# A change to a kernel

A Trainium2 kernel in Tile for eight cores. Each change is traced through the code before it is run; then its result is given, and at the end why.

## The inputs

From the reference program:

~~~python
D_MODEL = 1024
BATCH = 1
SEQ = 1024
DEPTH = 1
CTX_LEN = 256
GRID_W = 64
HEAD_DIM = 64
GQA_HEADS = 8
GQA_KV_HEADS = 2
GQA_GROUP = GQA_HEADS // GQA_KV_HEADS
DIFF_HEADS = 4
DIFF_V_DIM = 2 * HEAD_DIM
MIX_WIDTH = GQA_HEADS * HEAD_DIM + DIFF_HEADS * DIFF_V_DIM
A_Q_COLS = GQA_HEADS * HEAD_DIM
A_KV_COLS = GQA_KV_HEADS * HEAD_DIM
B_QK_COLS = DIFF_HEADS * 2 * HEAD_DIM
B_V_COLS = DIFF_HEADS * DIFF_V_DIM
QKV_COLS = A_Q_COLS + 2 * A_KV_COLS + 2 * B_QK_COLS + B_V_COLS
Q_BLOCK = 128
ROPE_THETA = 10000.0
N_EXPERTS = 32
TOP_K = 4
D_FF = D_MODEL
SWIGLU_ALPHA = 1.702
SWIGLU_LIMIT = 7.0
EXPERT_BLOCK = 128
N_MOD = 6
EPS = 1e-6
kernel_name = 'hybrid_gqa_diffattn_moe_dit_layer'
_drawn_inputs = setup_float32
def setup_float32(seed: int = 0) -> dict:
    key = jax.random.key(0)
    ks = jax.random.split(key, 21)
    f32 = jnp.float32
    nrm = lambda k, shape, s: jax.random.normal(k, shape, f32) * s
    return {
        'x': nrm(ks[0], (BATCH, SEQ, D_MODEL), 1.0),
        'c': nrm(ks[1], (BATCH, D_MODEL), 1.0),
        'ctx': nrm(ks[2], (BATCH, CTX_LEN, D_MODEL), 1.0),
        'c_ctx': nrm(ks[3], (D_MODEL,), 1.0),
        'w_ada': nrm(ks[4], (DEPTH, D_MODEL, N_MOD * D_MODEL), 0.5 * D_MODEL ** -0.5),
        'b_ada': nrm(ks[5], (DEPTH, N_MOD * D_MODEL), 0.02),
        'g_attn': 1.0 + nrm(ks[6], (DEPTH, D_MODEL), 0.05),
        'w_qkv': nrm(ks[7], (DEPTH, D_MODEL, QKV_COLS), D_MODEL ** -0.5),
        'gqa_q_norm': 1.0 + nrm(ks[8], (DEPTH, HEAD_DIM), 0.05),
        'gqa_k_norm': 1.0 + nrm(ks[9], (DEPTH, HEAD_DIM), 0.05),
        'diff_lambda': nrm(ks[10], (DEPTH, 4, HEAD_DIM), 0.1),
        'diff_subln': 1.0 + nrm(ks[11], (DEPTH, DIFF_V_DIM), 0.05),
        'w_o': nrm(ks[12], (DEPTH, MIX_WIDTH, D_MODEL), MIX_WIDTH ** -0.5),
        'g_ffn': 1.0 + nrm(ks[13], (DEPTH, D_MODEL), 0.05),
        'w_router': nrm(ks[14], (DEPTH, D_MODEL, N_EXPERTS), D_MODEL ** -0.5),
        'b_router': nrm(ks[15], (DEPTH, N_EXPERTS), 0.01),
        'w_in': nrm(ks[16], (DEPTH, N_EXPERTS, D_MODEL, 2 * D_FF), D_MODEL ** -0.5),
        'b_in': nrm(ks[17], (DEPTH, N_EXPERTS, 2 * D_FF), 0.02),
        'w_out': nrm(ks[18], (DEPTH, N_EXPERTS, D_FF, D_MODEL), D_FF ** -0.5),
        'b_out': nrm(ks[19], (DEPTH, N_EXPERTS, D_MODEL), 0.02),
        'g_final': 1.0 + nrm(ks[20], (D_MODEL,), 0.05),
    }
def setup_float32(seed=0):
    import zlib
    import numpy as np
    out = dict(_drawn_inputs(seed))
    spreads = {}
    factors = {'g_attn': 5.981,
     'gqa_q_norm': 8.0,
     'gqa_k_norm': 8.0,
     'diff_lambda': 3.655,
     'diff_subln': 3.831,
     'b_router': 21.079,
     'b_in': 23.407,
     'b_out': 29.661,
     'g_ffn': 3.292}
    for name, (base, spread) in spreads.items():
        noise = np.random.default_rng([zlib.crc32(name.encode()), seed]).standard_normal(out[name].shape)
        drawn = base * np.exp(spread * noise) if base else spread * noise
        out[name] = __import__('jax').numpy.asarray(drawn.astype(out[name].dtype))
    for name, factor in factors.items():
        out[name] = (out[name] * factor).astype(out[name].dtype)
    return out
def setup_inputs():
    return {k: jnp.asarray(v).astype(jnp.bfloat16) for k, v in setup_float32(0).items()}
~~~

## The kernel

This version passes the check below. Parts that the changes do not touch are left out, as marked.

~~~python
import math
import numpy as np
import concourse.bass as bass
from concourse import mybir
from concourse.engine_type import EngineType
F32 = mybir.dt.float32
BF = mybir.dt.bfloat16
FR = mybir.dt.float32r
F16 = mybir.dt.float16
U32 = mybir.dt.uint32
I32 = mybir.dt.int32
ALU = mybir.AluOpType
AF = mybir.ActivationFunctionType
AX = mybir.AxisListType
GROUPS = [list(range(8))]
EPS = 1e-6
TL = 64
CAP = 128 + TL
def input_shard_spec():
    ex = ("core_a", "core_b", "hbm")
    return {
        "w_in": (None, ex, None, None),
        "b_in": (None, ex, None),
        "w_out": (None, ex, None, None),
        "b_out": (None, ex, None),
    }
def _tables():
    rows = 1024 // 64
    row = np.repeat(np.arange(rows, dtype=np.float32), 64)
    col = np.tile(np.arange(64, dtype=np.float32), rows)
    inv = 10000.0 ** (-np.arange(16, dtype=np.float32) / 16)
    ang = np.stack([row[:, None] * inv, col[:, None] * inv], axis=1).astype(np.float32)
    cos, sin = np.cos(ang), np.sin(ang)
    c = np.stack([cos, cos], axis=2).reshape(1024, 64)
    s = np.stack([-sin, sin], axis=2).reshape(1024, 64)
    f = lambda a: a.reshape(8, 128, 64).transpose(1, 0, 2).reshape(128, 512)
    return np.concatenate([f(c), f(s)], axis=1).astype(np.float32)
def _consts():
    p = np.arange(128, dtype=np.float32)[:, None]
    j = np.tile(np.arange(8, dtype=np.float32)[None, :], (128, 1))
    one = np.ones_like(p)
    h, t = p // 64, p % 64
    return np.concatenate(
        [
            np.eye(128, dtype=np.float32),
            np.tile(np.arange(1, CAP + 1, dtype=np.float32)[None, :], (128, 1)),
# ... lines 47 to 50 left out
            1024 + p,
            2 * (1152 + p % TL),
            one,
            2 * one,
            0 * one,
            (p >= TL) * 1.0,
            CAP * (j[:, 0:6]),
        ],
        axis=1,
    ).astype(np.float32)
def kernel(tc, ins, outs):
    nc = tc.nc
    V, A, P, T, S = nc.vector, nc.scalar, nc.gpsimd, nc.tensor, nc.sync
# ... lines 64 to 66 left out
    w_in, w_out = ins["w_in"][0], ins["w_out"][0]
    b_in, b_out = ins["b_in"][0], ins["b_out"][0]
    tab = nc.inline_tensor(_tables(), name="rope_tab")
    cst_d = nc.inline_tensor(_consts(), name="const_tab")
    NCST = 128 + CAP + 128 + 17 + 6 + 6
    modrow_d = nc.dram_tensor("modrow", [32, 128], F32)
    h2_d = nc.dram_tensor("h2all", [1024, 1024], BF)
    y_d = nc.dram_tensor("ypart", [1280, 1024], BF)
    with tc.sbuf_pool(name="arena", bufs=1) as ar, tc.sbuf_pool(name="sm", bufs=1) as sm, tc.sbuf_pool(
        name="wk", bufs=2
    ) as wk:
        def at(name, shape, dt, off):
            return ar.tile(shape, dt, name=name, tag=name, offset=off)
        x_sb = at("x_sb", [128, 10, 1024], BF, 0)
        xT = at("xT", [128, 8, 1280], FR, 20480)
        wx = at("wx", [128, 8, 448], FR, 61440)
        wcx = at("wcx", [128, 8, 384], FR, 75776)
        wq = at("wq", [128, 8, 448], BF, 88064)
        rows = at("rows", [128, 10, 448], F32, 95232)
        TC = at("TC", [128, 8, 2, 64], F32, 113152)
        TS = at("TS", [128, 8, 2, 64], F32, 117248)
# ... lines 88 to 90 left out
        qT = [at(f"qT{c}", [128, 1024], FR, 154272 + 4096 * c) for c in range(2)]
        kT = [at(f"kT{c}", [128, 1280], FR, 162464 + 5120 * c) for c in range(2)]
        vec = sm.tile([18, 128], BF, name="vec")
        vec2 = sm.tile([76, 128], BF, name="vec2")
        gq = sm.tile([128, 2, 64], BF, name="gq")
        idf = sm.tile([128, 128], F32, name="idf")
        xo = sm.tile([128, 1024], BF, name="xo")
        tabs = at("tabs", [128, 2, 8, 64], F32, 139776)
        cst = sm.tile([128, NCST - 128], F32, name="cst")
        dl = sm.tile([128, 4, 64], BF, name="dl")
        subg = sm.tile([128, 128], BF, name="subg")
        brt = sm.tile([128, 32], BF, name="brt")
        wrt = sm.tile([128, 8, 32], BF, name="wrt")
        idb = sm.tile([128, 128], BF, name="idb")
        idr = sm.tile([128, 128], FR, name="idr")
        idh = sm.tile([128, 128], F16, name="idh")
        trih = sm.tile([128, 128], F16, name="trih")
        onesh = sm.tile([128, 128], F16, name="onesh")
        half = sm.tile([128, 32], F32, name="half")
        zt = at("zt", [128, 1024], BF, 121344)
        warm = sm.tile([128, 1], F32, name="warm")
# ... lines 112 to 116 left out
        vcol = sm.tile([128, 76], F32, name="vcol")
        vc = sm.tile([128, 18], F32, name="vc")
        va = sm.tile([128, 10, 65], F16, name="va")
        vb = sm.tile([128, 10, 129], F16, name="vb")
        lam = sm.tile([128, 1], F32, name="lam")
        ss = sm.tile([128, 10], F32, name="ss")
        rs = sm.tile([128, 10], F32, name="rs")
        mods = sm.tile([128, 8, 5], F32, name="mods")
        m2r = sm.tile([4, 128], F32, name="m2r")
        av = sm.tile([128, 2, 8], F32, name="av")
        shh = sm.tile([128, 2, 8], F16, name="shh")
        bx = at("bx", [128, 448], F32, 123392)
        bc = at("bc", [128, 384], F32, 125184)
        s2 = sm.tile([128, 10, 2], F32, name="s2")
        r2 = sm.tile([128, 10, 2], F32, name="r2")
        mxp = sm.tile([128, 2, 8, 3], F32, name="mxp")
        mxb = sm.tile([128, 16 + 128], BF, name="mxb")
        m1x = sm.tile([128, 5], F32, name="m1x")
        def rsqrt(dst, src, n, scale):
            tmp = wk.tile([128, n], F32, name="rsq", tag=f"rsq{n}")
            V.tensor_scalar(tmp[:], src, scale, EPS, op0=ALU.mult, op1=ALU.add)
            return P.tensor_tensor(dst, tmp[:], half[:, 0:n], ALU.pow)
        pid = S.partition_id()
        kv = pid // 4
        dh = pid // 2
        wo = at("wo", [128, 8, 1024], F16, 20480)
        wor = at("wor", [128, 8, 1024], BF, 123392)
        sh2r = at("sh2r", [8, 128], F32, 61440)
        sh2c = sm.tile([128, 8], FR, name="sh2c")
        lgc = sm.tile([128, 32], F32, name="lgc")
        rowb = at("rowb", [128, 4, 1024], F32, 36864)
        boutb = at("boutb", [128, 4, 1024], BF, 53248)
        x1 = at("x1", [128, 1024], F32, 61440)
        gff = at("gff", [128, 1024], BF, 65536)
        gfi = at("gfi", [128, 1024], BF, 67584)
        chunks = {}
        def wsrc(e, kind, h):
            if kind < 2:
                return w_in[e, :, kind * 1024 + h * 512 : kind * 1024 + h * 512 + 512].rearrange("(k p) c -> p k c", p=128)
            return w_out[e, h * 512 : h * 512 + 512, :].rearrange("(k p) c -> p k c", p=128)
        def wshape(kind):
            return [128, 8, 512] if kind < 2 else [128, 4, 1024]
        wlist = [(e, kind, h) for e in range(4) for kind, h in ((0, 0), (1, 0), (0, 1), (1, 1), (2, 0), (2, 1))]
        def load_weights(i0, i1, after=None):
            for i in range(i0, i1):
                e, kind, h = wlist[i]
                chunks[wlist[i]] = at(f"wc{i}", wshape(kind), BF, 69632 + 8192 * (i % 10))
                ld = S.dma_start(out=chunks[wlist[i]][:], in_=wsrc(e, kind, h))
                if after is not None:
                    start_after(ld, after)
                    after = None
        def start_after(inst, other):
            tc.add_manual_dep(
                inst.ins,
                other.ins.name,
                mybir.DependencyInfo(mybir.DependencyClass.Sync, mybir.DependencyReason.DATA),
                reason="start",
            )
        def pool_late(*fs):
            with tc.issue_after(last_pool[0].ins):
                for f in fs:
                    f()
        last_pool = [None]
        ORDER = {EngineType.PE, EngineType.Activation, EngineType.DVE, EngineType.SP}
        with tc.manual_schedule(engines=ORDER):
            S.dma_start(out=vec[0:8, :], in_=ins["c"][0].rearrange("(a b) -> a b", b=128))
            A.dma_start(out=vec[8:16, :], in_=ins["c_ctx"][:].rearrange("(a b) -> a b", b=128))
            A.dma_start(out=idf[:], in_=cst_d[:, 0:128])
            wa1v = w_ada[:, bass.ds(pid * 256, 256)].rearrange("(k p) c -> p k c", p=128)
            S.dma_start(out=wa1[:, 0:4], in_=wa1v[:, 0:4])
# ... lines 187 to 191 left out
            def wq_load(lo, w, src):
                return S.dma_start(out=wq[:, :, lo : lo + w], in_=wqv[:, :, bass.ds(src, w)])
            wq_load(64, 64, kv * 64 + 512)
            wq_load(192, 64, pid * 64 + 1280)
# ... lines 196 to 213 left out
            def pt_(name, shape, dt, tag):
                k = turn[tag] = turn.get(tag, -1) + 1
                bk = banks[tag]
                return pp.tile(shape, dt, name=f"{name}_{tag}{k}", tag=f"{name}_{tag}{k}", offset=2048 * bk[k % len(bk)])
# ... lines 218 to 220 left out
            e1 = sm.tile([128, 16], F32, name="e1")
# ... lines 222 to 224 left out
            sf = sm.tile([128, 2, 8], F32, name="sf")
            V.tensor_tensor(sf[:].rearrange("p v k -> p (v k)"), vc[:, 0:16], e1[:], ALU.mult)
            sc4 = sm.tile([128, 8, 4], BF, name="sc4")
# ... lines 228 to 235 left out
            m1s = sm.tile([128, 2, 4], F32, name="m1s")
# ... lines 237 to 271 left out
            def xpose(t):
                tp = pt_("tp", [128, 8, 128], BF, "tp")
                for k in range(8):
                    T.transpose(tp[:, k, :], x_sb[:, t, k * 128 : k * 128 + 128], idb[:])
                (V.tensor_copy if t in (1, 4, 8) else A.copy)(xT[:, :, t * 128 : t * 128 + 128], tp[:])
# ... lines 277 to 283 left out
            md = sm.tile([128, 16, 2], F32, name="md")
# ... lines 285 to 289 left out
            rsqrt(rs[:], ss[:], 10, 1.0 / 1024)
            def bias(v, bt, c0):
                bp = pt_("bp", [128, 448], F32, "mm")
                for k in range(8):
                    T.matmul(
                        bp[:, 0 : 448 - c0],
                        shh[:, v, k : k + 1].to_broadcast([128, 128]),
                        wq[:, k, c0:448],
                        start=k == 0,
                        stop=k == 7,
                    )
                V.tensor_copy(bt[:], bp[:, 0 : 448 - c0]) if v else A.copy(bt[:], bp[:, 0 : 448 - c0])
# ... lines 302 to 331 left out
            def heads_t(t0, t1, chs, tag="tq"):
                n = t1 - t0
                for ch in chs:
                    tq = pt_("tq", [128, 512], F32, tag)
                    for j in range(n):
                        T.matmul(tq[0:64, j * 128 : j * 128 + 128], qk[:, t0 + j, ch, :], idr[:], start=True, stop=True)
                    off = (t0 if ch % 2 else t0 - 2) * 128
                    dst = (kT if ch % 2 else qT)[ch // 2]
                    A.copy(dst[0:64, off : off + n * 128], tq[0:64, 0 : n * 128])
# ... lines 341 to 372 left out
            jk = sm.tile([128, 64], F32, name="jk")
# ... lines 374 to 389 left out
            def norms(t0, t1):
                rsqrt(
                    r2[:, t0:t1].rearrange("p a b -> p (a b)"),
                    s2[:, t0:t1].rearrange("p a b -> p (a b)"),
                    2 * (t1 - t0),
                    1.0 / 64,
                )
            def rope_b(t0):
                u = t0 - 2
                rope(t0, 1, tabs[:, 0, u : u + 4].unsqueeze(2).to_broadcast([128, 4, 2, 64]), tabs[:, 1, u : u + 4])
            def rope_a(t0, mid=None):
                u = t0 - 2
                nv = rv[:, t0 : t0 + 4, 0:2, :]
                V.tensor_tensor(nv, nv, r2[:, t0 : t0 + 4].unsqueeze(3).to_broadcast([128, 4, 2, 64]), ALU.mult)
                rope(t0, 0, TC[:, u : u + 4], TS[:, u : u + 4], mid)
            def values(t0, t1):
                P.tensor_copy(va[:, t0:t1, 0:64], rv[:, t0:t1, 4, :])
                A.copy(vb[:, t0:t1, 0:128], rows[:, t0:t1, 320:448])
# ... lines 408 to 433 left out
            m2s = sm.tile([128, 4, 2], F32, name="m2s")
            V.tensor_copy(m2s[:], mp2[:])
            m2 = sm.tile([128, 4], F32, name="m2")
# ... lines 437 to 459 left out
            send = [sm.tile([128, 8, w], F16, name=f"send{w}") for w in (64, 128)]
            recv = [sm.tile([128, 8, w], F16, name=f"recv{w}") for w in (64, 128)]
# ... lines 462 to 492 left out
            def set_max(s):
                c, h = order[s]
                j = c * 8 + 4 * h
                V.tensor_reduce(mxb[:, 64 + j : 68 + j], mxp[:, c, 4 * h : 4 * h + 4, :], axis=AX.X, op=ALU.max)
            def use_max(s):
                c, h = order[s]
                j = c * 8 + 4 * h
                rp = pt_("rp", [128, 512], F32, "st")
                for n in range(4):
                    T.matmul(rp[:, n * 128 : n * 128 + 128], mxb[:, j + n : j + n + 128], idb[:], start=True, stop=True)
                A.mul(qT[c][64:65, h * 512 : h * 512 + 512], rp[64:65, :], -1.0)
            def weigh(s, kt):
                c, h = order[s]
                st = pt_("st", [128, 512], F32, "s3" if s == 3 else "st")
                T.matmul(
                    st[:], kT[c][:, kt * 128 : kt * 128 + 128], qT[c][:, h * 512 : h * 512 + 512], start=True, stop=True
                )
                A.activation(pts[s][:, kt, :], st[:], AF.Exp, scale=0.125)
            late = []
            pos = []
            def mix_v(s, i):
# ... lines 514 to 520 left out
                rec = wk.tile([128, 1], F32, name="rec", tag="rec")
# ... lines 522 to 524 left out
                elif s >= 2:
                    V.tensor_scalar(send[c][:, 4 * h + i, :], po[:, 0:dv], rec[:], None, op0=ALU.mult)
                else:
                    late.append((send[c][:, 4 * h + i, :], po[:, 0:dv], rec[:]))
            def scale_out():
                while late:
                    A.mul(*late.pop(0))
            def exchange(c, between=lambda: None):
                with tc.collective(replica_groups=GROUPS, shared_outs=[recv[c][:]], sems=1) as cc:
                    inc = cc.remote_dma_broadcast_einops(
                        recv[c][:], send[c][:], remote_sem=cc.sems[0], rearrange="R p S f -> S p R f"
                    )
                    between()
                    cc.wait_inc(cc.sems[0], inc, acquire=[recv[c][:]])
# ... lines 539 to 542 left out
            s4 = sm.tile([128, 4], F32, name="s4")
            r4 = sm.tile([128, 4], F32, name="r4")
            A2 = rowb[:, 2, :]
            wrf = sm.tile([128, 8, 32], FR, name="wrf")
            def diff_stats():
                V.scalar_tensor_tensor(dd[:], recv[1][:, 1:8:2, :], lam[:], recv[1][:, 0:8:2, :], op0=ALU.mult, op1=ALU.add)
                V.tensor_tensor(sqd[:], dd[:], dd[:], ALU.mult)
                V.tensor_reduce(s4[:], sqd[:], axis=AX.X, op=ALU.add)
                rsqrt(r4[:], s4[:], 4, 1.0 / 128)
            def diff_mix():
                V.tensor_scalar(r4[:], r4[:], 1.0 - lam_init, None, op0=ALU.mult)
                for hh in range(4):
                    V.scalar_tensor_tensor(
                        mix[:, 512 + hh * 128 : 640 + hh * 128],
                        dd[:, hh, :],
                        r4[:, hh : hh + 1],
                        subg[:],
                        op0=ALU.mult,
                        op1=ALU.mult,
                    )
            pieces = [(s, j) for s in range(4) for j in range(10)]
            def more_max(n):
                for _ in range(n):
                    if pieces:
                        row_max(*pieces.pop(0))
# ... lines 568 to 572 left out
            S.dma_start(
                out=rowb[:].rearrange("p a b -> p (a b)"),
                in_=modrow_d[:, :].flatten().partition_broadcast(128),
            )
            S.dma_start(out=sh2r[:], in_=modrow_d[8:16, :])
            S.dma_start(out=gff[:], in_=ins["g_ffn"][0].partition_broadcast(128))
            S.dma_start(out=gfi[:], in_=ins["g_final"][:].partition_broadcast(128))
            S.dma_start(out=boutb[:], in_=b_out.partition_broadcast(128))
            load_weights(0, 6)
            keep = pt_("keep", [128, 512], F32, "fl")
            def keep_warm(n):
                for _ in range(n):
                    T.matmul(keep[:], idr[:], kT[1][:, 0:512], start=True, stop=True)
            for n in range(10):
                more_max(1)
                keep_warm(1 + n % 2)
            set_max(0)
            rope_a(6, lambda: more_max(2))
            use_max(0)
            lp = sm.tile([128, 2, 64], F32, name="lp")
            ls = sm.tile([128, 2], F32, name="ls")
            lam_init = 0.8 - 0.6 * math.exp(0.0)
            for s in range(4):
                for kt in range(10):
                    weigh(s, kt)
                    if s < 3:
                        more_max((1, 2, 1, 1, 1, 2, 0, 0, 0, 0)[kt])
                    if s < 3 and kt == 5:
                        set_max(s + 1)
                    if s < 3 and kt == 7:
                        use_max(s + 1)
                    if s < 2 and kt >= 8:
                        more_max(1)
                    if s == 0 and kt == 3:
                        heads_t(6, 10, (1, 0), "th")
                    if kt in ((2, 3, 4, 5) if s == 2 else (3, 5, 7, 9)):
                        scale_out()
                    if s in (1, 3) and kt in (2, 4, 6, 8):
                        mix_v(s - 1, kt // 2 - 1)
                    if s == 2 and kt in (1, 2, 3, 4):
                        mix_v(1, kt - 1)
                    if s == 2 and kt == 6:
                        exchange(1)
                    if s == 0 and kt == 0:
                        pool_late(
                            lambda: P.tensor_scalar(A2, A2, 1.0, 1.0, op0=ALU.add, op1=ALU.mult),
                            lambda: P.tensor_tensor(A2, A2, gff[:], ALU.mult),
                            lambda: P.tensor_copy(wrf[:], wrt[:]),
                            *(
                                lambda k=k: P.tensor_tensor(wo[:, k, :], wor[:, k, :], rowb[:, 0, :], ALU.mult)
                                for k in (4, 5, 6, 7, 0, 1, 2, 3)
                            ),
                        )
                    if (s, kt) == (3, 1):
                        sp8 = pt_("sp8", [128, 8], F32, "u")
                        T.transpose(sp8[:], sh2r[:], idf[0:8, 0:8])
                        V.tensor_copy(sh2c[:], sp8[:])
                    if (s, kt) == (3, 3):
# ... lines 631 to 639 left out
                        V.tensor_tensor(lgc[:], lp8[:], brt[:], ALU.add)
                    if s == 1 and kt == 6:
                        V.tensor_tensor(lp[:], dl[:, 0:4:2, :], dl[:, 1:4:2, :], ALU.mult)
                        V.tensor_reduce(ls[:], lp[:], axis=AX.X, op=ALU.add)
# ... lines 644 to 648 left out
            for i in range(4):
                mix_v(3, i)
            exchange(0)
            diff_mix()
            fl = pt_("fl", [128, 512], F32, "fl")
            for _ in range(4):
                T.matmul(fl[:], idb[:], boutb[:, 0, 0:512], start=True, stop=True)
            gtok = sm.tile([128, 8, 4], F32, name="gtok")
            xa = at("xa", [128, 1024], FR, 154272)
            h2b = [at(f"h2b{n}", [128, 512], BF, 162464 + 1024 * n) for n in range(2)]
            h2T = at("h2T", [128, 8, 128], FR, 158368)
            pws = [pt_(f"pw{n}", [128, 512], F32, "b") for n in range(2)]
            def project_out(kk):
                mt = pt_("mt", [128, 4, 128], F16, "a")
                for k in range(4):
                    kx = 4 * kk + k
                    T.transpose(mt[:, k, :], mix[:, kx * 128 : kx * 128 + 128], idh[:])
                V.tensor_copy(mixT[:, 4 * kk : 4 * kk + 4], mt[:])
                for n in range(2):
                    for k in range(4 * kk, 4 * kk + 4):
                        T.matmul(
                            pws[n][:], mixT[:, k, :], wo[:, k, n * 512 : n * 512 + 512], start=False, stop=k == 3
                        )
            for n in range(2):
                T.matmul(pws[n][:], idb[:], xo[:, n * 512 : n * 512 + 512], start=True, stop=False)
            project_out(1)
            mixed = A.copy(mix[:, 0:512].rearrange("p (r f) -> p r f", r=8), recv[0][:])
            load_weights(6, 8, mixed)
            project_out(0)
            s1 = sm.tile([128, 2], F32, name="s1")
            r1 = sm.tile([128, 1], F32, name="r1")
            sqx = at("sqx", [128, 1024], F32, 2048)
            lg = pt_("lg", [128, 32], F32, "c")
            for n in range(2):
                sl = slice(n * 512, n * 512 + 512)
                A.activation(sqx[:, sl], pws[n][:], AF.Square, accum_out=s1[:, n : n + 1])
                V.tensor_tensor(xa[:, sl], pws[n][:], A2[:, sl], ALU.mult)
            V.tensor_tensor(s1[:, 0:1], s1[:, 0:1], s1[:, 1:2], ALU.add)
            rsqrt(r1[:], s1[:, 0:1], 1, 1.0 / 1024)
            for n in range(2):
                ht = pt_("ht", [128, 4, 128], F32, "h")
                for k in range(4):
                    kx = 4 * n + k
                    T.matmul(ht[:, k, :], xa[:, kx * 128 : kx * 128 + 128], idr[:], start=True, stop=True)
                (A.copy if n else V.tensor_copy)(h2T[:, 4 * n : 4 * n + 4], ht[:])
            for n in range(2):
                sl = slice(n * 512, n * 512 + 512)
                V.scalar_tensor_tensor(
                    h2b[n][:], xa[:, sl].bitcast(F32), r1[:], rowb[:, 1, sl], op0=ALU.mult, op1=ALU.add
                )
            for k in range(8):
                T.matmul(lg[:], h2T[:, k, :], wrf[:, k, :], start=k == 0, stop=k == 7)
            for n in range(2):
                A.copy(x1[:, n * 512 : n * 512 + 512], pws[n][:])
            with tc.collective(replica_groups=GROUPS, shared_outs=[h2_d[:, :], gtok[:]], sems=2) as cc:
                def send_h(n):
                    return cc.remote_dma_broadcast_einops(
                        h2_d[:, 512 * n : 512 * n + 512], h2b[n][:], remote_sem=cc.sems[0], repeat="R p f -> S (R p) f"
                    )
                h_in = [send_h(0)]
                lgs = sm.tile([128, 32], F32, name="lgs")
                V.scalar_tensor_tensor(lgs[:], lg[:], r1[:], lgc[:], op0=ALU.mult, op1=ALU.add)
                m8 = sm.tile([128, 8], F32, name="m8")
                V.max(m8[:], lgs[:])
                ngm = sm.tile([128, 1], F32, name="ngm")
                V.tensor_scalar(ngm[:], m8[:, 0:1], -1.0, None, op0=ALU.mult)
                ex = sm.tile([128, 32], F32, name="ex")
                A.activation(ex[:], lgs[:], AF.Exp, bias=ngm[:])
                gsum = sm.tile([128, 1], F32, name="gsum")
# ... lines 718 to 727 left out
            bl1 = sm.tile([128, 32], F32, name="bl1")
# ... lines 729 to 735 left out
            ptok = sm.tile([128, 8, 4], F32, name="ptok")
            ptok2 = sm.tile([128, 8, 4], F32, name="ptok2")
            mskh = sm.tile([128, 9, 4], F16, name="mskh")
            P.memset(mskh[:, 8, :], 0.0)
            meta = sm.tile([128, 8, 4, 4], F16, name="meta")
            iota_h = sm.tile([128, CAP + TL], F16, name="iota_h")
            nrf = sm.tile([128, 1], F32, name="nrf")
            nri = sm.tile([128, 1], I32, name="nri")
            cnt = sm.tile([128, 4], F32, name="cnt")
            cmp6 = sm.tile([128, 6], F32, name="cmp6")
# ... lines 746 to 757 left out
            def pm_(name, shape, dt, tag):
                k = mturn[tag] = mturn.get(tag, -1) + 1
                bk = mbanks[tag]
                return pp.tile(shape, dt, name=f"{name}m{k}", tag=f"{name}m{k}", offset=2048 * bk[k % len(bk)])
# ... lines 762 to 776 left out
            mode = ["m"]
            def ew(name, shape, dt, off):
                uid[0] += 1
                return at(f"{name}_{uid[0]}", shape, dt, off)
            def slots(e, pt, base):
                sh = ew("S", [128, 8, CAP + TL], F16, base)
                for j in range(8):
                    V.tensor_scalar(sh[:, j, :], iota_h[:], pt[:, j, e : e + 1], None, op0=ALU.is_equal)
                return sh
            def small(name, e, shape, dt):
                if mode[0] == "m":
                    return sm.tile(shape, dt, name=f"{name}{e}")
                return wk.tile(shape, dt, name=name, tag="x" + name)
            def entries(e, sh):
                mpp = pm_("mpp", [128, 2, 4], F32, "mp")
                m = 2 * TL
                for j in range(8):
                    T.matmul(mpp[:, 0, :], sh[:, j, 0:128], meta[:, j, e, :], start=j == 0, stop=j == 7)
                for j in range(8):
                    T.matmul(mpp[0:m, 1, :], sh[:, j, 128 : 128 + m], meta[:, j, e, :], start=j == 0, stop=j == 7)
                ms = small("ms", e, [128, 2, 4], F32)
                if m < 128:
                    V.memset(ms[:, 1], 0.0)
                    V.tensor_copy(ms[:, 0], mpp[:, 0])
                    V.tensor_copy(ms[0:m, 1], mpp[0:m, 1])
                else:
                    V.tensor_copy(ms[:], mpp[:])
                gi = small("gi", e, [128, 2], F32)
                V.tensor_tensor(gi[:], ms[:, :, 0], ms[:, :, 1], ALU.add)
                ig = small("ig", e, [128, 2], U32)
                igi = V.tensor_scalar(ig[:], gi[:], -1.0, 0.0, op0=ALU.add, op1=ALU.max)
                return ms, ig, igi
            def fetch(ig, base):
                xg = []
                for b, n in ((0, 128), (1, TL)):
                    xg.append(ew("xg", [128, 1024], BF, base + 4096 + 2048 * b))
                    P.indirect_dma_start(
                        out=xg[b][0:n, :],
                        out_offset=None,
                        in_=h2_d[:, :],
                        in_offset=bass.IndirectOffsetOnAxis(ap=ig[0:n, b : b + 1], axis=0),
                    )
                return xg
            def targets(e, ms):
                un = small("un", e, [128, 2], F32)
                V.scalar_tensor_tensor(un[:], ms[:, :, 0], 0.0, spare, op0=ALU.is_equal, op1=ALU.mult)
                rw = small("rw", e, [128, 2], F32)
                V.tensor_tensor(rw[:], ms[:, :, 3], mulc, ALU.mult)
                V.tensor_tensor(rw[:], rw[:], un[:], ALU.add)
                isx = small("isx", e, [128, 2], U32)
                V.tensor_tensor(isx[:], rw[:], hadd, ALU.add)
                hg = small("hg", e, [128, 2], F32)
                V.tensor_scalar(hg[:], ms[:, :, 2], 0.5, None, op0=ALU.mult)
                return isx, hg
            def columns(xg, base):
                xgT = ew("xgT", [128, 8, CAP], BF, base + 8192)
                for kk in range(2):
                    tpx = pm_("tpx", [128, 4, CAP], BF, "tx")
                    for b, n in ((0, 128), (1, TL)):
                        for k in range(4):
                            kx = kk * 4 + k
                            T.transpose(
                                tpx[:, k, 128 * b : 128 * b + n], xg[b][0:n, kx * 128 : kx * 128 + 128], idb[0:n, 0:n]
                            )
                    (A.copy if kk else V.tensor_copy)(xgT[:, kk * 4 : kk * 4 + 4, :], tpx[:])
                return xgT
            def hidden(e, f, getw, xgT, act):
                h, fo = f // 4, (f % 4) * 128
                hp = pm_("hp", [128, 2, CAP], F32, "hp")
                for gl in range(2):
                    w = getw(gl, h)
                    for k in range(8):
                        T.matmul(hp[:, gl, :], w[:, k, fo : fo + 128], xgT[:, k, :], start=k == 0, stop=k == 7)
                xgl = wk.tile([128, CAP], F32, name="xgl")
                V.tensor_scalar(
                    xgl[:], hp[:, 0, :], vcol[:, 12 + e * 16 + f : 13 + e * 16 + f], 7.0, op0=ALU.add, op1=ALU.min
                )
                th = wk.tile([128, CAP], F32, name="th")
                A.activation(th[:], xgl[:], AF.Tanh, scale=0.851)
                xl = wk.tile([128, CAP], F32, name="xl")
                V.tensor_scalar(xl[:], hp[:, 1, :], bl1[:, e * 8 + f : e * 8 + f + 1], 8.0, op0=ALU.add, op1=ALU.min)
                tt = wk.tile([128, CAP], F32, name="tt")
                V.scalar_tensor_tensor(tt[:], th[:], 1.0, xgl[:], op0=ALU.add, op1=ALU.mult)
                V.scalar_tensor_tensor(act[:, f, :], xl[:], -6.0, tt[:], op0=ALU.max, op1=ALU.mult)
            def scatter(view, idx, src):
                P.indirect_dma_start(
                    out=view,
                    out_offset=bass.IndirectOffsetOnAxis(ap=idx, axis=0),
                    in_=src,
                    in_offset=None,
                    compute_op=ALU.add,
                )
            def gated_bias(e, ms, part, gb):
                if part == 0:
                    bg = ew("bg", [128, 1024], BF, 14336)
                    A.mul(bg[:], boutb[:, e, :], ms[:, 0, 2:3])
                    return bg, ew("bt", [128, 512], BF, 16384)
                q = slice((part - 1) * TL, part * TL)
                A.mul(gb[1][q, :], boutb[q, e, (part - 1) * 512 : part * 512], ms[q, 1, 2:3])
                return gb
            def out_main(e, getw, act, tg, gb):
                isx, hg = tg
                yb = ew("yb", [128, 1024], BF, 18432)
                for n in range(2):
                    sl = slice(n * 512, n * 512 + 512)
                    yp = pm_("yp", [128, 512], F32, "yp")
                    for f in range(8):
                        T.matmul(yp[:], act[:, f, 0:128], getw(2, f // 4)[:, f % 4, sl], start=f == 0, stop=f == 7)
                    V.scalar_tensor_tensor(yb[:, sl], yp[:], hg[:, 0:1], gb[0][:, sl], op0=ALU.mult, op1=ALU.add)
                scatter(y_d[:, :], isx[:, 0:1], yb[:])
            def out_tail(e, getw, act, tg, gb):
                isx, hg = tg
                yp = pm_("yp", [128, 512], F32, "yp")
                for f in range(8):
                    for n in range(2):
                        T.matmul(
                            yp[n * TL : n * TL + TL, :],
                            act[:, f, 128:CAP],
                            getw(2, f // 4)[:, f % 4, n * 512 : n * 512 + 512],
                            start=f == 0,
                            stop=f == 7,
                            tile_position=(0, n * TL),
                        )
                yb = ew("yb", [128, 512], BF, 20480)
                m = 2 * TL
                V.scalar_tensor_tensor(yb[0:m, :], yp[0:m, :], hg[0:m, 1:2], gb[1][0:m, :], op0=ALU.mult, op1=ALU.add)
                scatter(y_d[:, :].rearrange("r (h f) -> (r h) f", h=2), isx[0:m, 1:2], yb[0:m, :])
            x1c = [sm.tile([128, 512], F32, name=f"x1c{c}") for c in range(2)]
            gt2c = sm.tile([128, 512], F32, name="gt2c")
            gfc = sm.tile([128, 512], BF, name="gfc")
            pair = sm.tile([128, 128], F32, name="pair")
            for h in range(2):
                q, sl = slice(64 * h, 64 * h + 64), slice(512 * h, 512 * h + 512)
                pool_late(
                    lambda: P.tensor_copy(gt2c[q, :], rowb[q, 3, sl]),
                    lambda: P.tensor_copy(gfc[q, :], gfi[q, sl]),
                    lambda: P.tensor_tensor(pair[:, 64 * h : 64 * h + 64], idf[:, 0:64], idf[:, 64:128], ALU.add),
                )
            lists, shs = {}, {}
            xgs = {}
            def plan(e):
                lists[e] = entries(e, shs[e] if e in shs else slots(e, ptok, 21504 + 4096 * e))
            plan(0)
            xgs[0] = fetch(lists[0][1], 0)
            plan(1)
            xgs[1] = fetch(lists[1][1], 154272)
            load_weights(8, 24, lists[1][2])
            plan(2)
            xgT = columns(xgs[0], 0)
            shs[3] = slots(3, ptok, 21504 + 4096 * 3)
            for e in range(4):
                base = 154272 if e % 2 else 0
                nb = 0 if e % 2 else 154272
                def getw(kind, h):
                    return chunks[e, kind, h]
                act = ew("act", [128, 8, CAP], BF, base + 11264)
                gb = None
                for f in range(8):
                    hidden(e, f, getw, xgT, act)
                    if e == 0 and f == 1:
                        plan(3)
                    if f == 1 and e in (1, 2):
                        xgs[e + 1] = fetch(lists[e + 1][1], nb)
                    if f == 3 and e == 1:
                        V.tensor_reduce(nrf[:], cnt[:], axis=AX.X, op=ALU.max)
                        V.tensor_scalar(cmp6[:], capr, nrf[:], None, op0=ALU.is_lt)
                        V.tensor_reduce(nrf[:], cmp6[:], axis=AX.X, op=ALU.add)
                        V.tensor_copy(nri[:], nrf[:])
                    if f == 2:
                        tg = targets(e, lists[e][0])
                    if f in (3, 4, 5):
                        gb = gated_bias(e, lists[e][0], f - 3, gb)
                    if e == 1 and f in (0, 2, 6, 7):
                        c, h = f // 6, (f // 2) % 2 if f < 6 else f - 6
                        A.dma_start(
                            out=x1c[c][64 * h : 64 * h + 64, :],
                            in_=x1[64 * c : 64 * c + 64, 512 * h : 512 * h + 512],
                        )
                if e == 3:
                    out_tail(e, getw, act, tg, gb)
                    out_main(e, getw, act, tg, gb)
                else:
                    xgT = columns(xgs[e + 1], nb)
                    out_main(e, getw, act, tg, gb)
                    out_tail(e, getw, act, tg, gb)
            nr = nc.values_load(nri[0:1, 0:1], min_val=0, max_val=6)
            mode[0] = "x"
            with tc.If(nr > 1):
                V.tensor_copy(ptok2[:], ptok[:])
                with tc.For_i(1, nr):
                    V.tensor_scalar(ptok2[:], ptok2[:], -float(CAP), None, op0=ALU.add)
                    for e in range(4):
                        cur = {}
                        def getw(kind, h):
                            if (kind, h) not in cur:
                                if (kind, h) != (1, h) and kind < 2 or (kind, h) == (2, 0):
                                    cur.clear()
                                w = ew("wf", wshape(kind), BF, 21504 + 8192 * (kind % 2 if kind < 2 else h))
                                S.dma_start(out=w[:], in_=wsrc(e, kind, h))
                                cur[kind, h] = w
                            return cur[kind, h]
                        b2 = 154272
                        ms2, ig2, _ = entries(e, slots(e, ptok2, b2))
                        x2 = columns(fetch(ig2, b2), b2)
                        tg2 = targets(e, ms2)
                        act = ew("act", [128, 8, CAP], BF, b2 + 11264)
                        for f in range(8):
                            hidden(e, f, getw, x2, act)
                        gb = None
                        for part in range(3):
                            gb = gated_bias(e, ms2, part, gb)
                        out_main(e, getw, act, tg2, gb)
                        out_tail(e, getw, act, tg2, gb)
            wf = pm_("wf", [128, 512], F32, "hp")
            for _ in range(26):
                T.matmul(wf[:], idb[:], boutb[:, 0, 0:512], start=True, stop=True)
            psm.__exit__(None, None, None)
            pst = tc.psum_pool(name="pst", bufs=2, reuse_waits="tile")
            pp = pst.__enter__()
            yrs = [at(f"yr{c}", [128, 8, 512], BF, 20480 + 8192 * c) for c in range(2)]
            obs = [at(f"ob{c}", [128, 512], BF, 8192 + 1024 * c) for c in range(2)]
            fins = [at(f"fin{c}", [128, 8, 512], BF, 36864 + 8192 * c) for c in range(2)]
            s9 = sm.tile([128, 2], F32, name="s9")
            r9 = sm.tile([128, 2], F32, name="r9")
            with tc.collective(replica_groups=GROUPS, shared_outs=[y[:] for y in yrs], sems=2) as cc:
                incs = []
                for c in range(2):
                    incs.append(
                        sum(
                            cc.remote_dma_broadcast_einops(
                                yrs[c][64 * h : 64 * h + 64],
                                y_d[512 * c : 512 * c + 512, 512 * h : 512 * h + 512],
                                remote_sem=cc.sems[c],
# ... lines 1010 to 1014 left out
                    )
                for c in range(2):
                    cc.wait_inc(cc.sems[c], incs[c], acquire=[yrs[c][:]])
            fin_block = tc.collective(replica_groups=GROUPS, shared_outs=[y[:] for y in fins], sems=2)
            cc = fin_block.__enter__()
            f_in = []
            for c in range(2):
                yf = pp.tile([128, 512], F32, name="yf", tag="yf")
                for r in range(8):
                    T.matmul(yf[:], idb[:], yrs[c][:, r, :], start=r == 0, stop=r == 7)
                yt = at(f"yt{c}", [128, 512], F32, 2048 * c)
                V.tensor_tensor(yt[:], yf[:], gt2c[:], ALU.mult)
                V.tensor_tensor(x1c[c][:], x1c[c][:], yt[:], ALU.add)
                sq = at(f"sq{c}", [128, 512], F32, 4096 + 2048 * c)
                A.activation(sq[:], x1c[c][:], AF.Square, accum_out=s9[:, c : c + 1])
                sp = pp.tile([128, 1], F32, name="sp9", tag="sp9")
                T.matmul(sp[:], pair[:], s9[:, c : c + 1], start=True, stop=True)
                rsqrt(r9[:, c : c + 1], sp[:], 1, 1.0 / 1024)
                V.scalar_tensor_tensor(obs[c][:], x1c[c][:], r9[:, c : c + 1], gfc[:], op0=ALU.mult, op1=ALU.mult)
                f_in.append(
                    cc.remote_dma_broadcast_einops(
                        fins[c][:], obs[c][:], remote_sem=cc.sems[c], repeat="R p f -> S p R f"
                    )
                )
            for c in range(2):
# ... lines 1040 to 1047 left out
~~~

## The check

Each version is built for the chip and then run in the instruction-level simulator with its race detector on. The run must end, and the outputs must be finite and agree with the reference within bounds. A version can fail by a data race, a semaphore race, a deadlock, NaN or inf, wrong values, a read of memory that it has not written, or a refusal by the build. The simulator fills memory that was never written with NaN and refuses most reads of bytes that still belong to an earlier tile. Tile gives a tile its slot at its first write; tiles of one tag take their slots in the order in which the code first writes them, while other ready work may be reordered; a deadlock over slots is found when the kernel is built.

## Change 1, to the kernel above

~~~diff
--- before.py
+++ after.py
@@ -22,7 +22,6 @@
         "w_in": (None, ex, None, None),
         "b_in": (None, ex, None),
         "w_out": (None, ex, None, None),
-        "b_out": (None, ex, None),
     }
 def _tables():
     rows = 1024 // 64
@@ -145,7 +144,8 @@
         sh2c = sm.tile([128, 8], FR, name="sh2c")
         lgc = sm.tile([128, 32], F32, name="lgc")
         rowb = at("rowb", [128, 4, 1024], F32, 36864)
-        boutb = at("boutb", [128, 4, 1024], BF, 53248)
+        bo = at("bo", [32, 1024], BF, 53248)
+        bof = at("bof", [32, 1024], FR, 55296)
         x1 = at("x1", [128, 1024], F32, 61440)
         gff = at("gff", [128, 1024], BF, 65536)
         gfi = at("gfi", [128, 1024], BF, 67584)
@@ -577,7 +577,7 @@
             S.dma_start(out=sh2r[:], in_=modrow_d[8:16, :])
             S.dma_start(out=gff[:], in_=ins["g_ffn"][0].partition_broadcast(128))
             S.dma_start(out=gfi[:], in_=ins["g_final"][:].partition_broadcast(128))
-            S.dma_start(out=boutb[:], in_=b_out.partition_broadcast(128))
+            S.dma_start(out=bo[:], in_=b_out)
             load_weights(0, 6)
             keep = pt_("keep", [128, 512], F32, "fl")
             def keep_warm(n):
@@ -652,7 +652,7 @@
             diff_mix()
             fl = pt_("fl", [128, 512], F32, "fl")
             for _ in range(4):
-                T.matmul(fl[:], idb[:], boutb[:, 0, 0:512], start=True, stop=True)
+                T.matmul(fl[:], idb[:], gff[:, 0:512], start=True, stop=True)
             gtok = sm.tile([128, 8, 4], F32, name="gtok")
             xa = at("xa", [128, 1024], FR, 154272)
             h2b = [at(f"h2b{n}", [128, 512], BF, 162464 + 1024 * n) for n in range(2)]
@@ -866,15 +866,7 @@
                     in_offset=None,
                     compute_op=ALU.add,
                 )
-            def gated_bias(e, ms, part, gb):
-                if part == 0:
-                    bg = ew("bg", [128, 1024], BF, 14336)
-                    A.mul(bg[:], boutb[:, e, :], ms[:, 0, 2:3])
-                    return bg, ew("bt", [128, 512], BF, 16384)
-                q = slice((part - 1) * TL, part * TL)
-                A.mul(gb[1][q, :], boutb[q, e, (part - 1) * 512 : part * 512], ms[q, 1, 2:3])
-                return gb
-            def out_main(e, getw, act, tg, gb):
+            def out_main(e, getw, act, tg):
                 isx, hg = tg
                 yb = ew("yb", [128, 1024], BF, 18432)
                 for n in range(2):
@@ -882,9 +874,9 @@
                     yp = pm_("yp", [128, 512], F32, "yp")
                     for f in range(8):
                         T.matmul(yp[:], act[:, f, 0:128], getw(2, f // 4)[:, f % 4, sl], start=f == 0, stop=f == 7)
-                    V.scalar_tensor_tensor(yb[:, sl], yp[:], hg[:, 0:1], gb[0][:, sl], op0=ALU.mult, op1=ALU.add)
+                    V.scalar_tensor_tensor(yb[:, sl], yp[:], hg[:, 0:1], rowb[:, 3, sl], op0=ALU.mult, op1=ALU.mult)
                 scatter(y_d[:, :], isx[:, 0:1], yb[:])
-            def out_tail(e, getw, act, tg, gb):
+            def out_tail(e, getw, act, tg):
                 isx, hg = tg
                 yp = pm_("yp", [128, 512], F32, "yp")
                 for f in range(8):
@@ -897,25 +889,25 @@
                             stop=f == 7,
                             tile_position=(0, n * TL),
                         )
-                yb = ew("yb", [128, 512], BF, 20480)
+                yb = ew("yb", [128, 512], BF, 16384)
                 m = 2 * TL
-                V.scalar_tensor_tensor(yb[0:m, :], yp[0:m, :], hg[0:m, 1:2], gb[1][0:m, :], op0=ALU.mult, op1=ALU.add)
+                V.scalar_tensor_tensor(yb[0:m, :], yp[0:m, :], hg[0:m, 1:2], gt2t[0:m, :], op0=ALU.mult, op1=ALU.mult)
                 scatter(y_d[:, :].rearrange("r (h f) -> (r h) f", h=2), isx[0:m, 1:2], yb[0:m, :])
             x1c = [sm.tile([128, 512], F32, name=f"x1c{c}") for c in range(2)]
-            gt2c = sm.tile([128, 512], F32, name="gt2c")
+            gt2t = sm.tile([128, 512], F32, name="gt2t")
             gfc = sm.tile([128, 512], BF, name="gfc")
             pair = sm.tile([128, 128], F32, name="pair")
             for h in range(2):
                 q, sl = slice(64 * h, 64 * h + 64), slice(512 * h, 512 * h + 512)
                 pool_late(
-                    lambda: P.tensor_copy(gt2c[q, :], rowb[q, 3, sl]),
+                    lambda: P.tensor_copy(gt2t[h * TL : h * TL + TL, :], rowb[h * TL : h * TL + TL, 3, sl]),
                     lambda: P.tensor_copy(gfc[q, :], gfi[q, sl]),
                     lambda: P.tensor_tensor(pair[:, 64 * h : 64 * h + 64], idf[:, 0:64], idf[:, 64:128], ALU.add),
                 )
             lists, shs = {}, {}
             xgs = {}
             def plan(e):
-                lists[e] = entries(e, shs[e] if e in shs else slots(e, ptok, 21504 + 4096 * e))
+                lists[e] = entries(e, shs[e] if e in shs else slots(e, ptok, 20480 + 4096 * e))
             plan(0)
             xgs[0] = fetch(lists[0][1], 0)
             plan(1)
@@ -923,14 +915,13 @@
             load_weights(8, 24, lists[1][2])
             plan(2)
             xgT = columns(xgs[0], 0)
-            shs[3] = slots(3, ptok, 21504 + 4096 * 3)
+            shs[3] = slots(3, ptok, 20480 + 4096 * 3)
             for e in range(4):
                 base = 154272 if e % 2 else 0
                 nb = 0 if e % 2 else 154272
                 def getw(kind, h):
                     return chunks[e, kind, h]
                 act = ew("act", [128, 8, CAP], BF, base + 11264)
-                gb = None
                 for f in range(8):
                     hidden(e, f, getw, xgT, act)
                     if e == 0 and f == 1:
@@ -944,8 +935,19 @@
                         V.tensor_copy(nri[:], nrf[:])
                     if f == 2:
                         tg = targets(e, lists[e][0])
-                    if f in (3, 4, 5):
-                        gb = gated_bias(e, lists[e][0], f - 3, gb)
+                    if e == 0 and f == 2:
+                        gtp = pm_("gtp", [32, 128], F32, "mp")
+                        T.transpose(gtp[:], ex[:], idf[:])
+                        exT = at("exT", [32, 128], FR, 59392)
+                        V.tensor_copy(exT[:], gtp[:])
+                        A.copy(bof[:], bo[:])
+                    if e == 0 and f in (3, 4):
+                        sl = slice(f % 3 * 512, f % 3 * 512 + 512)
+                        gbp = pm_("gbp", [128, 512], F32, "mp")
+                        T.matmul(gbp[:], exT[:], bof[:, sl], start=True, stop=True)
+                        gbs = ew("gbs", [128, 512], F32, 14336 + 2048 * (f % 3))
+                        V.tensor_tensor(gbs[:], gbp[:], rowb[:, 3, sl], ALU.mult)
+                        P.tensor_tensor(x1[:, sl], x1[:, sl], gbs[:], ALU.add)
                     if e == 1 and f in (0, 2, 6, 7):
                         c, h = f // 6, (f // 2) % 2 if f < 6 else f - 6
                         A.dma_start(
@@ -953,12 +955,12 @@
                             in_=x1[64 * c : 64 * c + 64, 512 * h : 512 * h + 512],
                         )
                 if e == 3:
-                    out_tail(e, getw, act, tg, gb)
-                    out_main(e, getw, act, tg, gb)
+                    out_tail(e, getw, act, tg)
+                    out_main(e, getw, act, tg)
                 else:
                     xgT = columns(xgs[e + 1], nb)
-                    out_main(e, getw, act, tg, gb)
-                    out_tail(e, getw, act, tg, gb)
+                    out_main(e, getw, act, tg)
+                    out_tail(e, getw, act, tg)
             nr = nc.values_load(nri[0:1, 0:1], min_val=0, max_val=6)
             mode[0] = "x"
             with tc.If(nr > 1):
@@ -971,7 +973,7 @@
                             if (kind, h) not in cur:
                                 if (kind, h) != (1, h) and kind < 2 or (kind, h) == (2, 0):
                                     cur.clear()
-                                w = ew("wf", wshape(kind), BF, 21504 + 8192 * (kind % 2 if kind < 2 else h))
+                                w = ew("wf", wshape(kind), BF, 20480 + 8192 * (kind % 2 if kind < 2 else h))
                                 S.dma_start(out=w[:], in_=wsrc(e, kind, h))
                                 cur[kind, h] = w
                             return cur[kind, h]
@@ -982,14 +984,11 @@
                         act = ew("act", [128, 8, CAP], BF, b2 + 11264)
                         for f in range(8):
                             hidden(e, f, getw, x2, act)
-                        gb = None
-                        for part in range(3):
-                            gb = gated_bias(e, ms2, part, gb)
-                        out_main(e, getw, act, tg2, gb)
-                        out_tail(e, getw, act, tg2, gb)
+                        out_main(e, getw, act, tg2)
+                        out_tail(e, getw, act, tg2)
             wf = pm_("wf", [128, 512], F32, "hp")
             for _ in range(26):
-                T.matmul(wf[:], idb[:], boutb[:, 0, 0:512], start=True, stop=True)
+                T.matmul(wf[:], idb[:], gff[:, 0:512], start=True, stop=True)
             psm.__exit__(None, None, None)
             pst = tc.psum_pool(name="pst", bufs=2, reuse_waits="tile")
             pp = pst.__enter__()
@@ -1018,19 +1017,21 @@
             fin_block = tc.collective(replica_groups=GROUPS, shared_outs=[y[:] for y in fins], sems=2)
             cc = fin_block.__enter__()
             f_in = []
+            yfs = []
             for c in range(2):
-                yf = pp.tile([128, 512], F32, name="yf", tag="yf")
+                yfs.append(pp.tile([128, 512], F32, name="yf", tag="yf"))
                 for r in range(8):
-                    T.matmul(yf[:], idb[:], yrs[c][:, r, :], start=r == 0, stop=r == 7)
-                yt = at(f"yt{c}", [128, 512], F32, 2048 * c)
-                V.tensor_tensor(yt[:], yf[:], gt2c[:], ALU.mult)
-                V.tensor_tensor(x1c[c][:], x1c[c][:], yt[:], ALU.add)
+                    T.matmul(yfs[c][:], idb[:], yrs[c][:, r, :], start=r == 0, stop=r == 7)
+            for c in range(2):
+                V.tensor_tensor(x1c[c][:], x1c[c][:], yfs[c][:], ALU.add)
                 sq = at(f"sq{c}", [128, 512], F32, 4096 + 2048 * c)
                 A.activation(sq[:], x1c[c][:], AF.Square, accum_out=s9[:, c : c + 1])
+                xo9 = at(f"xo9{c}", [128, 512], F32, 2048 * c)
+                V.tensor_tensor(xo9[:], x1c[c][:], gfc[:], ALU.mult)
                 sp = pp.tile([128, 1], F32, name="sp9", tag="sp9")
                 T.matmul(sp[:], pair[:], s9[:, c : c + 1], start=True, stop=True)
                 rsqrt(r9[:, c : c + 1], sp[:], 1, 1.0 / 1024)
-                V.scalar_tensor_tensor(obs[c][:], x1c[c][:], r9[:, c : c + 1], gfc[:], op0=ALU.mult, op1=ALU.mult)
+                V.tensor_scalar(obs[c][:], xo9[:], r9[:, c : c + 1], None, op0=ALU.mult)
                 f_in.append(
                     cc.remote_dma_broadcast_einops(
                         fins[c][:], obs[c][:], remote_sem=cc.sems[c], repeat="R p f -> S p R f"
~~~

### Trace

1. Hunks, in the diff's order.
- `input_shard_spec` loses `b_out`, so each core gets all 32 rows.
- `boutb` at 53248 becomes `bo` [32,1024] BF at 53248 and `bof` [32,1024] FR at 55296.
- The DMA now fills `bo`.
- The `fl` filler reads `gff[:, 0:512]`.
- `gated_bias` goes. `out_main` and `out_tail` multiply by `rowb[:, 3]` and `gt2t`. The tail's `yb` moves from 20480 to 16384.
- `gt2c` becomes `gt2t`.
- `slots` bases and the overflow `wf` move from 21504 to 20480.
- At e=0, f=2, 3, 4: `gtp`, `exT`, `bof`, `gbp`, `gbs`, and a Pool add into `x1`.
- The overflow loop drops the bias parts, and the last filler reads `gff`.
- The tail makes both `yf` sums first, drops the gate multiply, adds `xo9`, and ends with `tensor_scalar`.

2. Does the load fit its tile? `b_out = ins["b_out"][0]` is now [32,1024], and `S.dma_start(out=bo[:], in_=b_out)` writes [32,1024] BF. Shapes and dtype agree. Ranges: `bo` 53248–55296, `bof` 55296–59392, `exT` (128 × 4 B) 59392–59904. `x1` begins at 61440 and `rowb` ends at 53248, so none of these overlap. The earlier owner of these bytes is `xT` (20480–61440), whose reads Tile orders before the new first writes, as it did for `boutb`'s bytes.

3. Do any readers of `boutb` remain? Printed uses were the load, two fillers and `gated_bias`; all four are changed. The fillers read `gff` at 65536–67584: [128,512] BF against `idb` BF, written by DMA on all 128 partitions. Later printed tiles start at 69632 for weights, and `x1` ends at 65536, so `gff` still holds its data at the last filler. Filler results are never used as output.

4. Is the algebra right? Before: y = Σ(yp·hg + gate·b), then × gate2, then + x1. After: `yp*hg*rowb[:,3]` is summed in `y_d`, and gate2·Σ gate·b goes into `x1`. These are equal if `ex` at e=0 holds the masked, normalised gates in router column order. `ex` is printed only as `A.activation(ex[:], lgs[:], AF.Exp, bias=ngm[:])`; the masking and division by `gsum` fall in left-out lines 718–727. Whether they rewrite `ex` in place cannot be settled from the print. The gate is taken unhalved, matching `ms[..., 2]`; the 0.5 in `hg` belongs to the tanh form only.

5. Which rows does `ex` index? `lgs` comes from `lg`, made from `h2T` of the core's 128 tokens, the same rows as `pws` copied into `x1`. `gtp` = transpose of [128,32] gives [32,128]; the matmul of `exT` [32,128] with `bof` [32,512] contracts 32 experts and yields [128 tokens, 512]. With all 32 biases local, no cross-core sum is needed, and the bias is added once.

6. Are the new operands legal? The transpose is F32 in, F32 identity, F32 out. `exT` and `bof` are both FR, K=32 from partition 0. `gbp` is 512 × 4 = 2048 B, one bank, with `start=True`. `V.tensor_tensor(gbs[:], gbp[:], rowb[:, 3, sl])` has a single PSUM input. The Pool add reads `x1` and `gbs`, both SBUF, which respects the Trainium skill's PSUM page rule that GpSimd cannot touch PSUM.

7. Could the "mp" turn cycle? PE order at e=0: f=1 `plan(3)` writes `mpp`; V copies it out. f=2: `gtp`, V copies it to `exT`, ACT makes `bof`. f=3: `gbp` needs `exT` and `bof`, both earlier in their queues; V reads `gbp` in the same trip. f=4 repeats. Every release is by an instruction traced before the next claim, even with one bank. Other tags' banks are in left-out lines, but a shared bank would be handed over by tile release in the same way. No cycle appears.

8. Do the scratch bytes collide? At e=0: act 11264 + 8·192·2 = 14336. f=3: 3%3=0, so `gbs` 14336–16384 and sl 0:512. f=4: 4%3=1, so 16384–18432 and sl 512:1024. Main `yb` is 18432–20480, tail `yb` 16384–17408. The tail's claim follows the Pool add that reads the second `gbs`, and Tile makes it wait. For e=1 to 3 the tail `yb` only meets the previous tail `yb` and its scatter.

9. Is `x1` complete when copied? The adds are traced at e=0; `A.dma_start(out=x1c...)` first runs at e=1, f=0 with `in_=x1[0:64, 0:512]`, and last at f=7 with x1[64:128, 512:1024]. The Pool write precedes each as a tracked RAW dependency. Pool is outside `ORDER`, so only that dependency orders it, which is sufficient. ACT waiting there cannot block the add: the add needs `gbs` and the old `x1`, both earlier ACT and V work.

10. Does `rowb[:, 3]` survive? It lies at 49152–53248. Slots for e=3 now span 32768–36864, ending exactly where `rowb` begins; the old 21504 base reached 37888. The overflow `wf` also ends at 36864. `fins[1]` spans 45056–53248, but its collective opens after the last `out_main`, and `shared_outs` names that tile. The Pool edit of `A2` touches row 2 only. So row 3 is intact.

11. Does `gt2t` match the tail? `yp[n*64 : n*64+64]` holds columns 512n to 512n+512. `gt2t[h*TL : h*TL+TL]` takes `rowb[same rows, 3, sl]` with sl starting at 512h. Both halves are written before the first tail. The lambdas run inside `pool_late` at once, so `h` is bound correctly. `gt2t` replaces `gt2c` at equal size.

12. Empty slots: `hg` is 0, so the product is 0 for finite `yp`; the bias never comes through there. Rows for the spare targets receive zeros.

13. The final stage: `pst` has bufs=2, two `yf` and two `sp9` tiles, four banks at most. Both `yf` live together in the two slots; neither needs a third. `xo9` 0–2048 and 2048–4096, `sq` 4096–8192, `obs` 8192–10240 are disjoint. `xo9` = x·g, then × r9, equals the old expression, and each V instruction has one PSUM operand at most.

14. Weighing: no race, cycle, unwritten read or illegal operand was found. The riskiest new access is the late read of `ex` as final gates, resting partly on left-out lines; the riskiest memory access is the Pool add to `x1`, closed by its position before the e=1 `A.dma_start` reads. The forecast is a pass, with wrong values as the remaining risk if `ex` is not normalised in place.

Verdict before the run: it passes the check (chance of passing: 84 in 100).

### Result

The version passed the check.

## Why change 1 passed

A near version deadlocked:

~~~text
concourse.bass_interp.DeadlockException: Deadlock detected!
Tile S_9_1605 (needed by I-1606, InstTensorScalarPtr from kernel.py::784) is waiting for a slot of tag 'S_9' (without tag= or offset=, a tile's tag is its name) of pool 'arena' (bufs=1); live tiles on the bytes of that tag's free slots: rowb_162.
Tile wc10_1524 (needed by I-1525, InstDMACopy from kernel.py::164) is waiting for a slot of tag 'wc10' (without tag= or offset=, a tile's tag is its name) of pool 'arena' (bufs=1); live tiles on the bytes of that tag's free slots: wc0_694.
If tiles on the same bytes must be live at the same time, give one of them other bytes, for example with offset= or a larger ring window.
[cut]
~~~

From that version to this one:

~~~diff
--- before.py
+++ after.py
@@ -890,5 +890,5 @@
                             tile_position=(0, n * TL),
                         )
-                yb = ew("yb", [128, 512], BF, 20480)
+                yb = ew("yb", [128, 512], BF, 16384)
                 m = 2 * TL
                 V.scalar_tensor_tensor(yb[0:m, :], yp[0:m, :], hg[0:m, 1:2], gt2t[0:m, :], op0=ALU.mult, op1=ALU.mult)
@@ -908,5 +908,5 @@
             xgs = {}
             def plan(e):
-                lists[e] = entries(e, shs[e] if e in shs else slots(e, ptok, 21504 + 4096 * e))
+                lists[e] = entries(e, shs[e] if e in shs else slots(e, ptok, 20480 + 4096 * e))
             plan(0)
             xgs[0] = fetch(lists[0][1], 0)
@@ -916,5 +916,5 @@
             plan(2)
             xgT = columns(xgs[0], 0)
-            shs[3] = slots(3, ptok, 21504 + 4096 * 3)
+            shs[3] = slots(3, ptok, 20480 + 4096 * 3)
             for e in range(4):
                 base = 154272 if e % 2 else 0
@@ -974,5 +974,5 @@
                                 if (kind, h) != (1, h) and kind < 2 or (kind, h) == (2, 0):
                                     cur.clear()
-                                w = ew("wf", wshape(kind), BF, 21504 + 8192 * (kind % 2 if kind < 2 else h))
+                                w = ew("wf", wshape(kind), BF, 20480 + 8192 * (kind % 2 if kind < 2 else h))
                                 S.dma_start(out=w[:], in_=wsrc(e, kind, h))
                                 cur[kind, h] = w
~~~

The place most likely to break was the lifetime of `rowb`, not any arithmetic. Before change 1 its last printed read was the Pool copy into `gt2c`, traced before `plan(0)`, so a later tile could claim its bytes. Now `out_main` reads `rowb[:, 3, sl]` for every expert.

`rowb` starts at 36864. A slots tile takes 8·256·2 = 4096 B. In the near version `slots(3, ptok, 21504 + 4096 * 3)` spanned 33792–37888, 1024 B into `rowb`. That tile is the ninth `ew` name, `S_9`, and the message says it waits while `rowb_162` is live. DVE keeps code order, so the later reads of `rowb` in `out_main` sit behind `S_9`'s first write: a cycle. `wc10`, waiting for `wc0`, likely follows: `wc0` is read by expert 0's `hidden`, which needs the stalled DVE.

With 20480 the span is 32768–36864 and stops where `rowb` begins. `wf` for kind 1, and for kind 2 with h 1, likewise moved from 29696–37888 to 28672–36864; its own failure was not run.

The deciding rule, from the message: tiles that must be live together need separate bytes. The near version gave no program, so nothing reached a chip.

The trace in hindsight. The forecast was right. Step 10 decided it: it recounted 32768–36864 against the old end of 37888 and put `rowb`'s start at the boundary. It judged only whether row 3 survives; the real danger was a build-time slot cycle, which the near version's message shows. Step 7 looked for cycles on "mp" alone.



Step 4 rested on left-out lines for `ex`, and step 13's count of banks on lines left out after `f_in`. The pass settles, in the simulator and for these inputs, that `ex` holds usable gates when read; that no slot or bank cycle remains was settled when the kernel was built.

To carry over. When a change adds later reads of a tile placed by offset, recompute the byte span of each tile first written before those reads; an overlap that was harmless after the old last read can become a slot deadlock.
